# A change to a kernel

A Trainium2 kernel in raw Bass. Each change is traced through the code before it is run; then its result is given, and at the end why.

## The inputs

From the reference program:

~~~python
D_MODEL = 1024
BATCH = 1
SEQ = 1024
DEPTH = 1
GRID_W = 64
CTX_LEN = 256
EPS = 1e-6
NEG_INF = -1e30
ROPE_THETA = 10000.0
N_BRANCH = 3
BRANCH_WIDTH = 512
GDN_HEADS = 4
GDN_DK = 128
GDN_DV = 128
GDN_CHUNK = 64
GDN_CONV = 4
SWA_Q_HEADS = 8
SWA_KV_HEADS = 2
SWA_GROUP = SWA_Q_HEADS // SWA_KV_HEADS
SWA_HEAD_DIM = 64
SWA_WINDOW = 128
SWA_BLOCK = 128
LRU_WIDTH = 512
LRU_BLOCKS = 8
LRU_CONV = 4
LRU_C = 8.0
N_EXPERTS = 16
EXPERT_HIDDEN = 2048
EC_CAPACITY = 2
IN_SIZES = (GDN_HEADS * GDN_DK, GDN_HEADS * GDN_DK, GDN_HEADS * GDN_DV, GDN_HEADS * GDN_DV,
            2 * GDN_HEADS, 2 * GDN_HEADS,
            SWA_Q_HEADS * SWA_HEAD_DIM, SWA_KV_HEADS * SWA_HEAD_DIM, SWA_KV_HEADS * SWA_HEAD_DIM,
            LRU_WIDTH, LRU_WIDTH,
            N_BRANCH * D_MODEL)
IN_SPLITS = tuple(sum(IN_SIZES[:i + 1]) for i in range(len(IN_SIZES) - 1))
D_IN = sum(IN_SIZES)
kernel_name = 'hybrid_gdn_swa_rglru_ecmoe_prefix_dit'
F32 = jnp.float32
~~~

The reference program's inputs, by name, type and shape:

~~~text
x: float32 [1, 1024, 1024]
c: float32 [1, 1024]
ctx: float32 [1, 256, 1024]
c_ctx: float32 [1024]
w_ada: float32 [1, 1024, 6144]
b_ada: float32 [1, 6144]
norm1_g: float32 [1, 1024]
norm2_g: float32 [1, 1024]
w_in: float32 [1, 1024, 6928]
gdn_conv_w: float32 [1, 4, 1536]
gdn_a_log: float32 [1, 2, 4]
gdn_dt_bias: float32 [1, 2, 4]
gdn_onorm_g: float32 [1, 128]
swa_qnorm_g: float32 [1, 64]
swa_knorm_g: float32 [1, 64]
swa_sink: float32 [1, 8]
lru_conv_w: float32 [1, 4, 512]
lru_conv_b: float32 [1, 512]
lru_gate_w: float32 [1, 2, 2, 8, 64, 64]
lru_gate_b: float32 [1, 2, 2, 512]
lru_lambda: float32 [1, 2, 512]
w_branch: float32 [1, 3, 512, 1024]
w_out: float32 [1, 1024, 1024]
w_router: float32 [1, 1024, 16]
w_exp_gate: float32 [1, 16, 1024, 2048]
w_exp_up: float32 [1, 16, 1024, 2048]
w_exp_down: float32 [1, 16, 2048, 1024]
~~~

## The kernel

This version passes the check below. Parts that the changes do not touch are left out, as marked.

~~~python
from contextlib import ExitStack
import concourse.bass as bass
from concourse import mybir
from concourse.alu_op_type import AluOpType as ALU
ACT = mybir.ActivationFunctionType
F32 = mybir.dt.float32
U32 = mybir.dt.uint32
AX = mybir.AxisListType.X
P = 128
D = 1024
KD = D // P
SEQ, CTX = 1024, 256
CT, XT = CTX // P, SEQ // P
NT = CT + XT
TOK = CTX + SEQ
EPS = 1e-6
BIG = 1e30
GH, GC = 4, 64
W5 = 512
C5 = W5 // P
SH, SKV, HD = 8, 2, 64
NQK = SH + SKV
KEYS = 3 * P + CTX
NE, EH = 16, 2048
CAP = 2 * SEQ // NE
Q0, Z0, AB0, S0, XR0, Y0, G0 = 0, 1536, 2048, 2064, 2832, 3344, 3856
# ... lines 27 to 31 left out
    at, out = 0, {}
# ... lines 33 to 42 left out
        self.nc, self.io, self.ctx = nc, io, ctx
        self.ps = ctx.enter_context(nc.psum_tensor("ps", [P, 8, 512], F32))
# ... lines 45 to 49 left out
        self.hT = None
    def keep(self, name, shape, dt=F32):
        return self.ctx.enter_context(self.nc.sbuf_tensor(name, shape, dt))
    def sem(self, name):
        self.sems.append(self.nc.alloc_semaphore(name=name))
        return self.sems[-1]
# ... lines 56 to 72 left out
def adaln(core):
    nc, io, ps = core.nc, core.io, core.ps
    GW = 512
    NG = 6 * D // GW
    RING = 3
    s_par, s_ld, s_silu = core.sem("ada_params"), [core.sem(f"ada_w{i}") for i in range(RING)], core.sem("ada_silu")
    s_mm, s_ev, s_sc = core.sem("ada_mm"), core.sem("ada_evac"), core.sem("ada_scale")
# ... lines 80 to 85 left out
        block = ctx.enter_context(nc.Block())
        def load(sp, g, slot):
            sp.dma_start(w[:, slot], w_view[:, :, bass.ts(g, GW)]).then_inc(s_ld[slot], 16)
        @block.sync
        def _(sp):
            sp.dma_start(core.col[:], io["col"]).then_inc(s_par, 16)
            sp.dma_start(core.con[:], io["con"]).then_inc(s_par, 16)
            sp.dma_start(core.row[:], io["row"]).then_inc(s_par, 16)
            for slot in range(RING):
                load(sp, slot, slot)
            with sp.Fori(1, NG // RING) as i:
                for slot in range(RING):
                    sp.wait_ge(s_mm, RING * (i - 1) + slot + 1)
                    load(sp, RING * i + slot, slot)
        @block.scalar
        def _(act):
            act.wait_ge(s_par, 48)
            nc.scalar.activation(sc[:], cc, ACT.Silu).then_inc(s_silu, 1)
        @block.tensor
        def _(pe):
            pe.wait_ge(s_silu, 1)
            with pe.Fori(0, NG // RING) as i:
                for slot in range(RING):
                    pe.wait_ge(s_ld[slot], 16 * i + 16)
                    pe.wait_ge(s_ev, RING * i) if slot == 0 else None
                    for n in range(GW // P):
                        for k in range(KD):
                            mm = nc.tensor.matmul(ps[:, slot, 2 * n:2 * n + 2], w[:, slot, k, n * P:(n + 1) * P],
                                                  sc[:, k, :], start=(k == 0), stop=(k == KD - 1))
                    mm.then_inc(s_mm, 1)
# ... lines 116 to 132 left out
def norm1(core):
    nc, io, ps = core.nc, core.io, core.ps
    hT = core.hT
# ... lines 136 to 140 left out
    with ExitStack() as ctx:
# ... lines 142 to 146 left out
        block = ctx.enter_context(nc.Block())
# ... lines 148 to 153 left out
        def _(sp):
            def body(i, _, peeled):
                for j in range(2):
                    if not peeled:
                        sp.wait_ge(s_xn, 2 * (i - 1) + j + 1)
                    sp.dma_start(x[:, j, :], x_view[2 * i + j]).then_inc(s_ld[j], 16)
            rounds(sp, body)
        @block.scalar
        def _(act):
            def body(i, x_tiles, peeled):
# ... lines 164 to 182 left out
        def _(dve):
            def body(i, x_tiles, peeled):
# ... lines 185 to 205 left out
        def _(pe):
            def body(i, _, peeled):
                for j in range(2):
                    t = 2 * i + j
                    pe.wait_ge(s_xn, t + 1)
                    if not peeled:
                        pe.wait_ge(s_ea, 2 * (i - 1) + j + 1)
                        pe.wait_ge(s_ed, 2 * (i - 1) + j + 1)
                    for k in range(KD):
                        tr = nc.tensor.transpose(ps[:, 2 * j + k // H, (k % H) * P:(k % H + 1) * P],
                                                 xn[:, j, k * P:(k + 1) * P], ident)
                    tr.then_inc(s_tr, 1)
            rounds(pe, body)
class Serial:
    def __init__(self, eng, sem, base=0):
        self.eng, self.sem, self.base, self.n = eng, sem, base, 0
# ... lines 222 to 238 left out
    sp.dma_start(dst, core.io["w_in"].rearrange("(k p) n -> p k n", p=P)[:, :, col:col + width]).then_inc(sem, 16)
# ... lines 240 to 243 left out
def lru(core):
    nc, io, ps, hT = core.nc, core.io, core.ps, core.hT
    gy = core.branch[2]
    s_w = [core.sem(f"lru_w{i}") for i in range(2)]
    s_lgw, s_pad = core.sem("lru_gate_weights"), core.sem("lru_padding")
    s_mm, s_xr, s_gy = core.sem("lru_projected"), core.sem("lru_xr_kept"), core.sem("lru_gelu_kept")
# ... lines 250 to 254 left out
    with ExitStack() as ctx:
        def sb(name, shape):
            return ctx.enter_context(nc.sbuf_tensor(name, shape, F32))
# ... lines 258 to 262 left out
        R, I, T, S = (sb("lru_" + n, [P, 2, TOK]) for n in "RITS")
        iu = sb("lru_iu", [P, TOK])
        block = ctx.enter_context(nc.Block())
# ... lines 266 to 272 left out
        def _(sp):
            load_w_in(core, sp, w[:, 0], XR0, W5, s_w[0])
            load_w_in(core, sp, w[:, 1], Y0, W5, s_w[1])
            sp.dma_start(lgw[:].rearrange("p d g c n -> p (d g c n)"), io["lgw"]).then_inc(s_lgw, 16)
        @block.gpsimd
        def _(pool):
            nc.gpsimd.memset(xr[:, :, 0:2], 0.0)
            nc.gpsimd.memset(xr[:, :, 2 + CTX:5 + CTX], 0.0)
            nc.gpsimd.memset(xr[:, :, PADDED - 1:PADDED], 0.0).then_inc(s_pad, 1)
            for n, (c, d) in enumerate(UNITS):
                pool.wait_ge(s_ri, n + 1)
                pool.wait_ge(s_u, c + 1)
                if n:
                    pool.wait_ge(s_unit, n)
                for a, (at, num, _) in zip(u_of(c), ((0, CTX, 0), (CTX, SEQ, 0))):
                    op = nc.gpsimd.tensor_tensor(iu[:, at:at + num], I[:, d, at:at + num], a, ALU.mult)
                op.then_inc(s_iu, 1)
# ... lines 290 to 399 left out
PADK = P + SEQ + P
KEYCOLS = PADK + CTX
def swa_project(core, qT, kT, V):
    nc, io, ps, hT = core.nc, core.io, core.ps, core.hT
    flat = ps[:].rearrange("p b n -> p (b n)")
    s_w, s_zero, s_con = core.sem("swa_w"), core.sem("swa_zeroed"), core.sem("swa_tables")
    s_mm, s_v, s_sq, s_ss, s_rt, s_dve, s_rd = (core.sem("swap_" + n) for n in
                                          ("projected", "v_kept", "squares", "means", "roots", "dve_steps", "banks_read"))
    s_g, s_pp, s_rope, s_tr, s_ev = (core.sem("swap_" + n) for n in ("gained", "pool_products", "rotated", "transposed", "evacuated"))
    with ExitStack() as ctx:
        def sb(name, shape):
            return ctx.enter_context(nc.sbuf_tensor(name, shape, F32))
# ... lines 412 to 417 left out
        block = ctx.enter_context(nc.Block())
# ... lines 419 to 422 left out
        def heads(tile):
            return slice(NQ, NQK) if tile < CT else slice(0, NQK)
        def bank(tile):
            o = 1024 * (tile % 2)
            return flat[:, o:o + 768]
        @block.sync
        def _(sp):
            sp.dma_start(core.swa_con[:], io["swa_con"]).then_inc(s_con, 16)
            load_w_in(core, sp, w[:], S0, 768, s_w)
            sp.wait_ge(s_con, 16)
# ... lines 433 to 480 left out
        def _(act):
            def keep(n):
                act.wait_ge(s_tr, n + 1)
                o = 2048 + 1024 * (n % 2)
                if n >= CT:
                    nc.scalar.copy(qT[:, :, (n - CT) * P:(n - CT + 1) * P],
                                   flat[:, o:o + 512].rearrange("p (g q) -> p g q", g=4))
                at = PADK + n * P if n < CT else P + (n - CT) * P
                nc.scalar.copy(kT[:, at:at + P], flat[:, o + 512:o + 640]).then_inc(s_ev, 1)
# ... lines 490 to 540 left out
def swa_attend(core, qT, kT, V):
    nc, io, ps = core.nc, core.io, core.ps
# ... lines 543 to 547 left out
    with ExitStack() as ctx:
        def sb(name, shape):
            return ctx.enter_context(nc.sbuf_tensor(name, shape, F32))
        S = sb("swa_S", [P, 2, KEYS])
        pr = sb("swa_P", [P, 2, KEYS])
        PT = sb("swa_PT", [P, 2, 5, 4, P])
        sc = sb("swa_cols", [P, 2, 8])
        block = ctx.enter_context(nc.Block())
        mask = core.a("smask").rearrange("p (m s) -> p m s", m=3)
        sink = core.r("sink")
        JOBS = [(n, kv, g) for n in range(XT) for kv in range(SKV) for g in range(4)]
# ... lines 559 to 599 left out
        def _(dve):
# ... lines 601 to 611 left out
            for m, (n, kv, g) in enumerate(JOBS):
                b, o = m % 2, 1024 * (m % 2)
                kind = 0 if n == 0 else 2 if n == XT - 1 else 1
                slot = 2 * g + kv
# ... lines 616 to 627 left out
        def _(act):
# ... lines 629 to 636 left out
            for m, (n, kv, g) in enumerate(JOBS):
                b, slot = m % 2, 2 * g + kv
# ... lines 639 to 646 left out
def swa(core):
    core.branch[1] = core.keep("branch_swa", [P, C5, SEQ])
    with ExitStack() as ctx:
        def sb(name, shape):
            return ctx.enter_context(core.nc.sbuf_tensor(name, shape, F32))
        core.swa_con = sb("swa_tables_sb", [P, PSWA_N])
# ... lines 653 to 655 left out
class Gdn:
    def __init__(self, core, ctx):
        def sb(name, shape):
            return ctx.enter_context(core.nc.sbuf_tensor(name, shape, F32))
# ... lines 660 to 662 left out
def gdn_project(core, G):
    nc, io, ps, hT = core.nc, core.io, core.ps, core.hT
    flat = ps[:].rearrange("p b n -> p (b n)")
    GW = 256
    CH = 3 * C5
    s_w = [core.sem(f"gdn_w{i}") for i in range(2)]
    names = ("padded", "projected", "raw_kept", "conv", "silu", "by_tokens", "squares", "means", "roots", "dve_steps",
             "tok_kept", "turned_back", "turned_kept")
    s_pad, s_mm, s_raw, s_cv, s_si, s_tt, s_sq, s_ss, s_rt, s_dve, s_tk, s_tb, s_tbk = (core.sem("gdnp_" + n) for n in names)
    with ExitStack() as ctx:
        def sb(name, shape):
            return ctx.enter_context(nc.sbuf_tensor(name, shape, F32))
# ... lines 675 to 681 left out
        block = ctx.enter_context(nc.Block())
# ... lines 683 to 692 left out
        def _(sp):
            for n in range(CH * P // GW):
                if n >= 2:
                    sp.wait_ge(s_mm, 2 * (n - 1))
                load_w_in(core, sp, w[:, n % 2], Q0 + n * GW, GW, s_w[n % 2])
        @block.gpsimd
        def _(pool):
            for b in range(2):
                nc.gpsimd.memset(raw[:, b, 0:2], 0.0)
                nc.gpsimd.memset(raw[:, b, 2 + CTX:5 + CTX], 0.0)
                nc.gpsimd.memset(raw[:, b, PADDED - 1:PADDED], 0.0).then_inc(s_pad, 1)
# ... lines 704 to 803 left out
def gdn_gates(core, G):
    nc, io, ps, hT = core.nc, core.io, core.ps, core.hT
    s_w, s_ab, s_dve, s_x, s_z, s_be, s_g, s_sum, s_gb, s_e = (core.sem("gdng_" + n) for n in (
        "w", "projected", "dve_steps", "shifted", "exp", "beta", "decay", "summed", "sums_kept", "exps"))
    with ExitStack() as ctx:
        def sb(name, shape):
            return ctx.enter_context(nc.sbuf_tensor(name, shape, F32))
        w = sb("gdn_w_ab", [P, KD, 16])
        x, z, t1, t2, acc, ea = (sb("gdn_sp_" + n, [P, NT, 8]) for n in ("x", "z", "s", "q", "acc", "ea"))
        block = ctx.enter_context(nc.Block())
# ... lines 814 to 817 left out
        def _(sp):
            load_w_in(core, sp, w[:], AB0, 16, s_w)
        @block.tensor
        def _(pe):
            pe.wait_ge(s_w, 16)
            for t in range(NT):
                for k in range(KD):
                    mm = nc.tensor.matmul(ab[:, t, :], hT[:, k, t * P:(t + 1) * P], w[:, k, :],
                                          start=(k == 0), stop=(k == KD - 1))
            mm.then_inc(s_ab, 1)
            pe.wait_ge(s_g, 1)
            for d in range(2):
                nc.tensor.matmul(sums[:, :, 4 * d:4 * d + 4], core.k("tri128")[:, d * P:(d + 1) * P],
                                 G.g[:, :, 4 * d:4 * d + 4], start=True, stop=True)
            nc.tensor.matmul(total, core.k("blk"), G.g[:], start=True, stop=True).then_inc(s_sum, 1)
        @block.scalar
        def _(act):
            act.wait_ge(s_ab, 1)
            nc.scalar.activation(G.beta[:], ab[:, :, 8:16], ACT.Sigmoid).then_inc(s_be, 1)
            act.wait_ge(s_x, 1)
            nc.scalar.activation(z[:], x[:], ACT.Abs).then_inc(s_z, 1)
            act.wait_ge(s_z, 1)
            nc.scalar.activation(z[:], z[:], ACT.Exp, scale=-1.0).then_inc(s_z, 1)
            nc.scalar.activation(ea[:, 0, :], core.r("alog"), ACT.Exp).then_inc(s_z, 1)
            act.wait_ge(s_gb, 2)
            nc.scalar.activation(t1[:], G.gb[:], ACT.Exp).then_inc(s_e, 1)
            nc.scalar.activation(G.el[:], t2[:], ACT.Exp).then_inc(s_e, 1)
        @block.vector
        def _(dve):
# ... lines 847 to 855 left out
            dve.wait_ge(s_sum, 1)
            v.tensor_copy(G.gb[:], sums).then_inc(s_gb, 1)
            dve.wait_ge(s_gb, 1)
            v.tensor_tensor(t2[:], total, G.gb[:], ALU.subtract).then_inc(s_gb, 1)
            dve.wait_ge(s_e, 2)
# ... lines 861 to 867 stand in the diff
                 PT=LEVELS - 1, Pk=LEVELS - 1, X=LEVELS, powers=LEVELS, scaled=1, qe="latent", uw=1, w_kept=1, u_kept=1,
# ... lines 869 to 882 stand in the diff
        ident, ones = core.k("ident"), core.k("ones")
        tri, md, mdt, strict = (core.k(n).rearrange("p (d j) -> p d j", d=2) for n in ("tri", "md", "mdt", "strict"))
        HALF = [slice(0, GC), slice(GC, P)]
        def tile_of(s, d):
            return s if d == 0 else (CT - 1 - s if s < CT else NT + CT - 1 - s)
        def chunk(d, i):
            return i if d == 0 else 1 - i
        def wide(a):
            return a.unsqueeze(1).broadcast_to([P, GH, GC])
        def cols(a, t, d, n):
            return a[:, t, 4 * d:4 * d + 4].unsqueeze(2).broadcast_to([P, GH, n])
        def bank(d, b):
            return ps[:, 4 * d + b, :]
        def heads(a):
# ... lines 897 to 906 stand in the diff
                if s:
# ... lines 908 to 913 stand in the diff
                for c in BOTH:
                    t0 = t * P + GC * c
                    for hd in range(GH):
                        k = G.kT[:, hd, t0:t0 + GC]
                        mm = mmul(bank(d, 0)[HALF[c], 256 + GC * hd:256 + GC * hd + GC], k, k, start=True, stop=True)
                        if s >= CT:
                            mm = mmul(bank(d, 2)[HALF[c], GC * hd:GC * hd + GC], k, G.qT[:, hd, t0 - CTX:t0 - CTX + GC],
                                      start=True, stop=True)
                mm.then_inc(q["grams"], 1)
            def turn_A(s, d):
# ... lines 924 to 927 left out
                for c in BOTH:
                    for hd in range(GH):
                        mm = mmul(bank(d, 2)[HALF[c], GC * hd:GC * hd + GC], Pw[d][HALF[c], hd, :],
                                  ident[HALF[c], HALF[c]], start=True, stop=True)
                mm.then_inc(q["A_turned"], 1)
            def power(s, d, lev):
                q = S[d]
                if lev:
                    pe.wait_ge(q["Pk"], (LEVELS - 1) * s + lev)
                if lev < LEVELS - 1:
# ... lines 938 to 945 stand in the diff
                        if lev < LEVELS - 1:
                            mm = mmul(bank(d, 0)[HALF[c], at], XP[d][HALF[c], hd, 1, :], Pm, start=True, stop=True)
# ... lines 948 to 954 stand in the diff
                pe.wait_ge(q["X"], LEVELS * (s + 1))
                pe.wait_ge(q["scaled"], s + 1)
                pe.wait_ge(q["exp_rows"], s + 1)
                for c in BOTH:
# ... lines 959 to 965 stand in the diff
                if i == 0:
                    pe.wait_ge(q["w_kept"], s + 1)
                pe.wait_ge(q["state_kept"], 1 + 2 * s + i)
                for hd in range(GH):
                    mm = mmul(bank(d, 0)[HALF[c], P * hd:P * hd + P], wT[d][:, hd, HALF[c]], St[d][:, hd, :],
                              start=True, stop=True)
                mm.then_inc(q["ws"], 1)
            def scan_out(s, d, i):
                q, c = S[d], chunk(d, i)
# ... lines 975 to 977 left out
                for hd in range(GH):
                    mm = mmul(bank(d, 1)[:, P * hd:P * hd + P], ke[d][HALF[c], hd, :], vn[d][HALF[c], hd, :],
                              start=True, stop=True)
                mm.then_inc(q["state"], 1)
                if s >= CT:
                    if i == 0:
                        pe.wait_ge(q["qe"], s - CT + 1)
# ... lines 985 to 1009 stand in the diff
            step = Serial(dve, s_dve)
            def make_rows(s, d):
                if s:
                    dve.wait_ge(S[d]["grams"], s)
                v.tensor_tensor(rows[d][:], wide(tri[:, d, :]), cols(G.g, tile_of(s, d), d, GC), ALU.mult)                    .then_inc(S[d]["rows"], 1)
            def make_diffs(s, d):
                q, t = S[d], tile_of(s, d)
# ... lines 1017 to 1022 left out
            def make_A(s, d):
                q = S[d]
                dve.wait_ge(q["beta_mask"], s + 1)
                if s:
                    dve.wait_ge(q["powers"], LEVELS * s)
                v.tensor_tensor(Pw[d][:], heads(bank(d, 0)[:, 256:512]), bm[d][:], ALU.mult).then_inc(q["A"], 1)
                if s >= CT:
                    dve.wait_ge(q["exp_DT"], s - CT + 1)
                    v.tensor_tensor(QKD[d][:], heads(bank(d, 2)[:, 0:256]), DT[d][:], ALU.mult).then_inc(q["qkd"], 1)
            def first_X(s, d):
                q = S[d]
                dve.wait_ge(q["PT"], (LEVELS - 1) * s + 1)
                if s:
                    dve.wait_ge(q["uw"], s)
                v.scalar_tensor_tensor(XP[d][:, :, 0, :], XP[d][:, :, 1, :], -1.0, wide(core.k("ident64")),
                                       ALU.mult, ALU.add).then_inc(q["X"], 1)
            def next_X(s, d, lev):
# ... lines 1040 to 1047 stand in the diff
            def new_v(s, d, i):
                q, h = S[d], HALF[chunk(d, i)]
                dve.wait_ge(q["ws"], 2 * s + i + 1)
                dve.wait_ge(q["u_kept"], s + 1)
                v.tensor_tensor(flat(vn[d][h]), flat(u[d][h]), bank(d, 0)[h, :], ALU.subtract).then_inc(q["v_new"], 1)
            def new_state(s, d, i):
                q, c, t = S[d], chunk(d, i), tile_of(s, d)
                last = GC - 1 if d == 0 else 0
# ... lines 1056 to 1059 left out
                for hd in range(GH):
                    op = v.scalar_tensor_tensor(St[d][:, hd, :], St[d][:, hd, :], E[d][:, c, hd, last:last + 1],
                                                bank(d, 1)[:, P * hd:P * hd + P], ALU.mult, ALU.add)
                op.then_inc(q["state_kept"], 1)
                if s >= CT:
                    other = NT + CT - 1 - s
# ... lines 1066 to 1072 stand in the diff
                v.memset(St[d][:], 0.0).then_inc(S[d]["state_kept"], 1)
            for s in range(NT):
                for d in BOTH:
                    make_rows(s, d)
                for d in BOTH:
                    make_diffs(s, d)
                for d in BOTH:
# ... lines 1080 to 1093 left out
        def _(act):
            def exps(s, d):
                q = S[d]
                act.wait_ge(q["diffs"], s + 1)
                nc.scalar.activation(D[d][:], D[d][:], ACT.Exp, scale=-1.0).then_inc(q["exp_D"], 1)
# ... lines 1099 to 1102 left out
                if s > CT:
                    act.wait_ge(q["qe"], s - CT)
                nc.scalar.activation(E[d][:].rearrange("p c h j -> p (c h j)"), bank(d, 1), ACT.Exp).then_inc(q["exp_rows"], 1)
            def keep_PT(s, d, lev):
# ... lines 1107 to 1109 left out
                else:
                    act.wait_ge(q["powers"], LEVELS * s + lev)
                    if lev == 1:
                        act.wait_ge(q["X"], LEVELS * s + 1)
                nc.scalar.copy(XP[d][:, :, 1, :], heads(bank(d, 2)[:, 0:256])).then_inc(q["PT"], 1)
            def keep_P(s, d, lev):
                q = S[d]
                act.wait_ge(q["powers"], LEVELS * s + lev)
                nc.scalar.copy(Pw[d][:], heads(bank(d, 0)[:, 0:256])).then_inc(q["Pk"], 1)
# ... lines 1119 to 1137 stand in the diff
            tri_full = core.k("tri128").rearrange("p (d c j) -> p d c j", d=2, c=2)
            for s in range(NT):
                for d in BOTH:
                    q, t = S[d], tile_of(s, d)
                    if s:
                        pool.wait_ge(q["grams"], s)
                    for c in BOTH:
                        op = g.tensor_tensor(rows_full[d][:, c], wide(tri_full[:, d, c]), cols(G.g, t, d, GC), ALU.mult)
# ... lines 1146 to 1148 left out
                    g.tensor_tensor(bm[d][:], wide(strict[:, d, :]), cols(G.beta, t, d, GC), ALU.mult)                        .then_inc(q["strict_beta"], 1)
                for d in BOTH:
# ... lines 1151 to 1153 left out
                    g.tensor_tensor(bm[d][:], bm[d][:], D[d][:], ALU.mult).then_inc(q["beta_mask"], 1)
                for d in BOTH:
# ... lines 1156 to 1161 left out
                    g.tensor_tensor(ke[d][:], G.ktok[:, t], cols(G.el, t, d, P), ALU.mult).then_inc(q["scaled"], 1)
                if s < CT:
                    continue
                for d in BOTH:
# ... lines 1166 to 1170 left out
                    g.tensor_tensor(qe[d][:].rearrange("p h (c j) -> p h c j", c=2),
                                    G.qT[:, :, x:x + P].rearrange("p h (c j) -> p h c j", c=2),
                                    E[d][:].rearrange("p c h j -> p h c j"), ALU.mult).then_inc(q["qe"], 1)
def gdn_finish(core):
    nc, io, ps, hT = core.nc, core.io, core.ps, core.hT
    oT = core.branch[0]
    flat = ps[:].rearrange("p b n -> p (b n)")
    s_w, s_sq, s_ss, s_mean, s_rt, s_dve, s_dg, s_rows, s_mm, s_z, s_n, s_y = (core.sem("gdnf_" + n) for n in (
        "w", "squares", "sums", "means", "roots", "dve_steps", "diagonals", "rows", "projected", "silu", "normed", "done"))
    with ExitStack() as ctx:
        def sb(name, shape):
            return ctx.enter_context(nc.sbuf_tensor(name, shape, F32))
# ... lines 1183 to 1187 left out
        block = ctx.enter_context(nc.Block())
        sums = ps[:, 7, 0:XT * GH].rearrange("p (t h) -> p t h", h=GH)
        @block.sync
        def _(sp):
            load_w_in(core, sp, w[:], Z0, W5, s_w)
        @block.tensor
        def _(pe):
# ... lines 1195 to 1200 left out
            pe.wait_ge(s_w, 16)
            for n in range(2 * C5):
                c, half = divmod(n, 2)
# ... lines 1204 to 1208 left out
                mm.then_inc(s_mm, 1)
# ... lines 1210 to 1215 left out
        def _(act):
            nc.scalar.activation(sq[:], oT[:], ACT.Square).then_inc(s_sq, 1)
            act.wait_ge(s_mean, 1)
            nc.scalar.activation(st[:, 1], st[:, 0], ACT.Sqrt).then_inc(s_rt, 1)
            for n in range(2 * C5):
                c, half = divmod(n, 2)
                act.wait_ge(s_mm, n + 1)
                nc.scalar.activation(zs[:, c, 512 * half:512 * half + 512], ps[:, n % 3, :], ACT.Silu).then_inc(s_z, 1)
        @block.vector
        def _(dve):
# ... lines 1226 to 1231 left out
            for t in range(XT):
                if t >= 2:
                    dve.wait_ge(s_rows, t - 1)
                v.tensor_tensor(diag[:, t % 2], core.k("ident").unsqueeze(1).broadcast_to([P, GH, P]),
                                st[:, 2, t, :].unsqueeze(2).broadcast_to([P, GH, P]), ALU.mult).then_inc(s_dg, 1)
# ... lines 1237 to 1242 left out
            v.tensor_tensor(oT[:], oT[:], zs[:], ALU.mult).then_inc(s_y, 1)
            dve.wait_ge(s_y, 1)
def gdn(core, dump=None):
# ... lines 1246 to 1255 left out
def dump_many(core, parts):
    nc = core.nc
    s = nc.alloc_semaphore(name="dumped")
    with nc.Block() as block:
        @block.sync
        def _(sp):
            for at, ap in parts:
                n = 1
                for m in ap.shape[1:]:
                    n *= m
                names = "abcd"[:len(ap.shape) - 1]
                src = ap.rearrange(f"p {' '.join(names)} -> p ({' '.join(names)})") if len(names) > 1 else ap
# ... lines 1268 to 1309 stand in the diff
            with pe.Fori(1, KD // 2) as i:
# ... lines 1311 to 1327 stand in the diff
            with dve.Fori(0, KD // 2) as i:
                step = Serial(dve, s_dve, 4 * i)
# ... lines 1330 to 1342 stand in the diff
    s_dve, s_dg, s_mm, s_cp = (core.sem("rows_" + n) for n in ("dve_steps", "diagonals", "spread", "kept"))
    with ExitStack() as ctx:
        diag = ctx.enter_context(nc.sbuf_tensor("rows_diag", [P, 2, 4, P], F32))
        sc2 = ctx.enter_context(nc.sbuf_tensor("rows_scale2", [P, KD], F32))
        block = ctx.enter_context(nc.Block())
        mods = core.mods
        cols = (mods[:, 2 * KD:3 * KD, 0], sc2[:], mods[:, 3 * KD:4 * KD, 0], mods[:, 5 * KD:6 * KD, 0])
        JOBS = [(r, q) for r in range(4) for q in range(2)]
        @block.vector
        def _(dve):
            v = nc.vector
            step = Serial(dve, s_dve)
            step(v.scalar_tensor_tensor(sc2[:], mods[:, 4 * KD:5 * KD, 0], 1.0, core.c("n2"), ALU.add, ALU.mult))
            for n, (r, q) in enumerate(JOBS):
                if n >= 2:
                    dve.wait_ge(s_mm, n - 1)
                v.tensor_tensor(diag[:, n % 2], core.k("ident").unsqueeze(1).broadcast_to([P, 4, P]),
                                cols[r][:, 4 * q:4 * q + 4].unsqueeze(2).broadcast_to([P, 4, P]), ALU.mult).then_inc(s_dg, 1)
        @block.tensor
        def _(pe):
            for n, (r, q) in enumerate(JOBS):
                pe.wait_ge(s_dg, n + 1)
                nc.tensor.matmul(ps[:, n, :], core.k("ones"), diag[:, n % 2].rearrange("p a b -> p (a b)"),
                                 start=True, stop=True).then_inc(s_mm, 1)
        @block.scalar
        def _(act):
            for n, (r, q) in enumerate(JOBS):
                act.wait_ge(s_mm, n + 1)
                row = rows[:, r, :] if r < 3 else core.moe_gain[:]
                nc.scalar.copy(row[:, 512 * q:512 * q + 512], ps[:, n, :]).then_inc(s_cp, 1)
            act.wait_ge(s_cp, len(JOBS))
def project_out(core, mixT, rows, affT, h2_dram):
    nc, io, ps = core.nc, core.io, core.ps
    s_w, s_x, s_o, s_h = core.sem("out_w"), [core.sem(f"out_x_in{i}") for i in range(2)], \
        [core.sem(f"out_stored{i}") for i in range(2)], [core.sem(f"h2_stored{i}") for i in range(2)]
    names = ("projected", "x1", "squares", "means", "roots", "dve_steps", "h2", "turned", "turned_kept", "logits", "max",
             "exps", "probs", "probs_turned", "aff_kept", "bank_read")
    s_mm, s_x1, s_sq, s_ss, s_rt, s_dve, s_h2, s_tr, s_tk, s_lg, s_mx, s_ex, s_pr, s_pt, s_ak, s_br = (core.sem("out_" + n) for n in names)
    with ExitStack() as ctx:
        def sb(name, shape):
            return ctx.enter_context(nc.sbuf_tensor(name, shape, F32))
# ... lines 1384 to 1389 left out
        block = ctx.enter_context(nc.Block())
# ... lines 1391 to 1394 left out
        def _(sp):
            sp.dma_start(w[:], io["w_out"].rearrange("(k p) n -> p k n", p=P)).then_inc(s_w, 16)
            sp.dma_start(wr[:], io["w_router"].rearrange("(k p) n -> p k n", p=P)).then_inc(s_w, 16)
# ... lines 1398 to 1502 left out
def choose(core, affT, idx, gate):
    nc, ps = core.nc, core.ps
    ROUNDS = CAP // 8
    s_dve, s_sel, s_tr, s_end = (core.sem("topk_" + n) for n in ("steps", "chosen", "turned", "kept"))
    with ExitStack() as ctx:
        best = ctx.enter_context(nc.sbuf_tensor("topk_best", [NE, CAP], F32))
        at = ctx.enter_context(nc.sbuf_tensor("topk_at", [NE, CAP], U32))
        at_f = ctx.enter_context(nc.sbuf_tensor("topk_at_f", [NE, CAP], F32))
        block = ctx.enter_context(nc.Block())
# ... lines 1512 to 1526 left out
        def _(pe):
            pe.wait_ge(s_sel, 1)
            nc.tensor.transpose(ps[:, 0, 0:NE], at_f[:], core.k("ident")[0:NE, 0:NE])
            nc.tensor.transpose(ps[:, 0, 64:64 + NE], best[:], core.k("ident")[0:NE, 0:NE]).then_inc(s_tr, 1)
def experts(core, idx, gate, h2_dram):
    nc, io, ps = core.nc, core.io, core.ps
    PIECES_E, RING, FN = 12, 6, EH // 512
    s_w = [core.sem(f"moe_w{i}") for i in range(RING)]
# ... lines 1535 to 1538 left out
    with ExitStack() as ctx:
        def sb(name, shape, dt=F32):
            return ctx.enter_context(nc.sbuf_tensor(name, shape, dt))
# ... lines 1542 to 1544 left out
        si, hid, hT = sb("moe_silu_sb", [P, 2, 512]), sb("moe_hidden_sb", [P, 2, 512]), sb("moe_hiddenT", [P, FN, 4, P])
        y = sb("moe_y_sb", [P, 2, D])
        block = ctx.enter_context(nc.Block())
# ... lines 1548 to 1551 left out
        def _(sp):
            def load(e, j):
                sp.dma_start(w[:, j % RING, :], pieces[e, j]).then_inc(s_w[j % RING], 16)
# ... lines 1555 to 1584 left out
        def _(pe):
# ... lines 1586 to 1589 left out
            def body(i, peeled):
                for b in range(2):
# ... lines 1592 to 1608 left out
                    for n in range(FN):
                        if not (peeled and b == 0 and n < 2):
                            pe.wait_ge(s_hid, FN * e + n - 1)
                        for u in range(2):
                            j = 2 * n + u
                            pe.wait_ge(s_w[j % RING], 16 * (2 * e + j // RING + 1))
# ... lines 1615 to 1620 left out
                    for n in range(FN):
                        j = 2 * FN + n
                        pe.wait_ge(s_w[j % RING], 16 * (2 * e + j // RING + 1))
# ... lines 1624 to 1637 left out
        def _(act):
            def body(i, peeled):
                for b in range(2):
                    e = 2 * i + b
                    act.wait_ge(s_xt, e + 1)
                    nc.scalar.copy(xT[:, b].rearrange("p k t -> p (k t)"), ps[:, 4:6, :].rearrange("p b n -> p (b n)")).then_inc(s_xk, 1)
                    for n in range(FN + 1):
# ... lines 1645 to 1649 left out
                        if n:
# ... lines 1651 to 1653 left out
                            nc.scalar.copy(hT[:, n - 1].rearrange("p f t -> p (f t)"), ps[:, 4 + (n - 1) % 2, :]).then_inc(s_hk, 1)
# ... lines 1655 to 1658 left out
        def _(dve):
            v = nc.vector
            def body(i, peeled):
                for b in range(2):
# ... lines 1663 to 1673 left out
                    v.scalar_tensor_tensor(y[:, b, :], ps[:, 6:8, :].rearrange("p b n -> p (b n)"), gcur[:, b:b + 1],
                                           core.moe_gain[:], ALU.mult, ALU.mult).then_inc(s_y, 1)
# ... lines 1676 to 1678 left out
def tail(core, dump):
    nc = core.nc
    h2_dram = nc.dram_tensor("h2_rows", [SEQ, D], F32, kind="Internal").ap()
    with ExitStack() as ctx:
        def sb(name, shape, dt=F32):
            return ctx.enter_context(nc.sbuf_tensor(name, shape, dt))
        mixT = sb("mixT", [P, KD, SEQ])
        core.phase(merge, mixT)
        rows = sb("mod_rows_sb", [P, 3, D])
        core.phase(mod_rows, rows)
        if dump == "mixT":
            return dump_sbuf(core, mixT[:].rearrange("p a b -> p (a b)"))
        core.phase(project_out, mixT, rows, core.affT, h2_dram)
    if dump == "x1":
        return
    return h2_dram
# ... lines 1695 to 1702 stand in the diff
        with ExitStack() as mixers:
            core.ctx = mixers
            core.hT = core.keep("hT", [P, KD, TOK])
            core.phase(norm1)
            core.branch = [core.keep("branch_gdn", [P, C5, SEQ]), None, None]
            if dump in (None, "gdn", "gdnp", "x1"):
# ... lines 1709 to 1726 left out
def dump_sbuf(core, ap):
    nc = core.nc
    s = nc.alloc_semaphore(name="dumped")
    with nc.Block() as block:
        @block.sync
        def _(sp):
            sp.dma_start(core.io["out"], ap).then_inc(s, 16)
            sp.wait_ge(s, 16)
def host_arrays(i):
# ... lines 1736 to 1767 left out
    for kind in range(3):
# ... lines 1769 to 1773 left out
    by_tile = lambda v: v.reshape(XT, P, 32).transpose(1, 0, 2).reshape(P, -1)
    con = dict(ident=np.eye(P), ones=np.ones((P, P)), ident64=lo == j, blk=same, tri128=tri128, tri=tri, md=md, mdt=mdt,
               strict=strict, smask=np.concatenate(sm, 1), cos=by_tile(np.cos(ang)), sin=by_tile(np.sin(ang)))
    swa_con = np.concatenate([np.asarray(con[n], f) for n in PSWA], axis=1)
    con = np.concatenate([np.asarray(con[n], f) for n in PCON], axis=1)
    gw = g["lru_gate_w"][0]
    lgw = np.zeros((P, 2, 2, C5, P), f)
    for b in range(8):
# ... lines 1782 to 1788 stand in the diff
    wg, wu, wd = g["w_exp_gate"][0], g["w_exp_up"][0], g["w_exp_down"][0]
    pieces = np.empty((NE, 12, P, 4096), f)
    for q in range(4):
        for u, a in enumerate((wg, wu)):
            pieces[:, 2 * q + u] = a[:, :, 512 * q:512 * q + 512].reshape(NE, KD, P, 512).transpose(0, 2, 1, 3).reshape(NE, P, -1)
        pieces[:, 8 + q] = wd[:, 512 * q:512 * q + 512].reshape(NE, 4, P, D).transpose(0, 2, 1, 3).reshape(NE, P, -1)
# ... lines 1795 to 1799 left out
def kernel(**inputs):
# ... lines 1801 to 1805 left out
    io = {n: nc.dram_tensor(n, a.shape, F32, kind="ExternalInput").ap() for n, a in arrays.items()}
    io["out"] = nc.dram_tensor("out", [SEQ, D], F32, kind="ExternalOutput").ap()
# ... lines 1808 to 1810 left out
~~~

## The check

Each version is built for the chip and then run in the instruction-level simulator with its race detector on. The run must end, and the outputs must be finite and agree with the reference within bounds. A version can fail by a data race, a semaphore race, a deadlock, NaN or inf, wrong values, a read of memory that it has not written, or a refusal by the build. The simulator fills memory that was never written with NaN and refuses most reads of bytes that still belong to an earlier tile.

## Change 1, to the kernel above

~~~diff
--- before.py
+++ after.py
@@ -861,7 +861,7 @@
             dve.wait_ge(s_be, 1)
             step(v.tensor_tensor(G.bg[:], G.beta[:], t1[:], ALU.mult))
 def gdn_scan(core, G):
-    nc, ps = core.nc, core.ps
+    nc, io, ps, hT = core.nc, core.io, core.ps, core.hT
     oT = core.branch[0]
     LEVELS = 6
     names = dict(rows=1, rows_full=1, grams=1, diffs=1, exp_D=1, exp_DT="latent", exp_rows=1, beta_mask=1, A=1, qkd="latent", A_turned=1,
@@ -869,14 +869,22 @@
                  ws=2, v_new=2, o="2 latent", state=2, state_kept="1 + 2", o_kept="2 latent", strict_beta=1)
     S = [{n: core.sem(f"gdns_{n}{d}") for n in names} for d in range(2)]
     s_dve = core.sem("gdns_dve_steps")
+    GROUPS, FILL, STAGES = 3 * KD, 3, 13
+    JOBS = 2 * GROUPS
+    s_gw, s_gst = [core.sem(f"gate_w{i}") for i in range(2)], [core.sem(f"gate_stored{i}") for i in range(2)]
+    s_gmm, s_gcp = core.sem("gate_multiplied"), core.sem("gate_copied")
     with ExitStack() as ctx:
+        gw0 = ctx.enter_context(nc.sbuf_tensor("gate_w_sb", [P, KD, P], F32))
+        gw = (gw0[:], core.late[:, 1, :].rearrange("p (k n) -> p k n", k=KD))
+        gl = core.late[:, 0, :].rearrange("p (b t) -> p b t", b=2)
         def sb(name, shape):
             return [ctx.enter_context(nc.sbuf_tensor(f"gdns_{name}{d}", shape, F32)) for d in range(2)]
         rows, D, DT, bm = (sb(n, [P, GH, GC]) for n in ("rows", "D", "DT", "bm"))
         diff = rows
         QKD, Pw = sb("QKDT", [P, GH, GC]), sb("P", [P, GH, GC])
         XP = sb("XP", [P, GH, 2, GC])
-        kbg, ke, vb, u, vn, St, wT, qe = (sb(n, [P, GH, P]) for n in ("kbg", "ke", "vb", "u", "vn", "S", "wT", "qe"))
+        kbg, ke, vb, u, St, wT, qe = (sb(n, [P, GH, P]) for n in ("kbg", "ke", "vb", "u", "S", "wT", "qe"))
+        vn = u
         rows_full = sb("rows_full", [P, 2, GH, GC])
         E = sb("E", [P, 2, GH, GC])
         block = ctx.enter_context(nc.Block())
@@ -897,10 +905,46 @@
             return a.rearrange("p (h j) -> p h j", h=GH)
         def flat(a):
             return a.rearrange("p h e -> p (h e)")
+        def right(hd):
+            return slice(4 * GC + GC * hd, 5 * GC + GC * hd)
         BOTH = range(2)
+        def last_place(job):
+            return (KD * job + KD - 1) // FILL
+        def jobs_between(a, b):
+            return [j for j in range(JOBS) if a <= last_place(j) < b]
+        @block.sync
+        def _(sp):
+            def load(g, slot):
+                sp.dma_start(gw[slot], io["w_gates"][g].rearrange("p (k n) -> p k n", k=KD)).then_inc(s_gw[slot], 16)
+            def store(i, j):
+                sp.wait_ge(s_gcp, 12 * i + j + 1)
+                sp.dma_start(core.gate_dram[2 * i + j // 6, j % 2, :, (j // 2) % 3, :], gl[:, j % 2, :])\
+                    .then_inc(s_gst[j % 2], 16)
+            load(0, 0)
+            load(1, 1)
+            for i in range(GROUPS // 6):
+                for j in range(12):
+                    store(i, j)
+                    if j % 2 and 6 * i + j // 2 + 2 < GROUPS:
+                        load(6 * i + j // 2 + 2, (j // 2) % 2)
+            for b in BOTH:
+                sp.wait_ge(s_gst[b], 16 * GROUPS)
         @block.tensor
         def _(pe):
             mmul = nc.tensor.matmul
+            def fill(s, stage):
+                place = STAGES * s + stage
+                for n in range(FILL * place, min(FILL * place + FILL, JOBS * KD)):
+                    job, k = divmod(n, KD)
+                    g, half = divmod(job, 2)
+                    if k == 0 and half == 0:
+                        pe.wait_ge(s_gw[g % 2], 16 * (g // 2 + 1))
+                    if k == 0 and job >= 2:
+                        pe.wait_ge(s_gcp, job - 1)
+                    mm = mmul(ps[:, 3 + 4 * half, :], gw[g % 2][:, k, :], hT[:, k, CTX + 512 * half:CTX + 512 * half + 512],
+                              start=(k == 0), stop=(k == KD - 1))
+                    if k == KD - 1:
+                        mm.then_inc(s_gmm, 1)
             def grams(s, d):
                 q, t = S[d], tile_of(s, d)
                 pe.wait_ge(q["rows"], s + 1)
@@ -908,6 +952,8 @@
                     pe.wait_ge(q["v_new"], 2 * s)
                     pe.wait_ge(q["state_kept"], 1 + 2 * s)
                     pe.wait_ge(q["w_kept"], s)
+                if s > CT:
+                    pe.wait_ge(q["o_kept"], 2 * (s - CT))
                 mmul(bank(d, 0)[:, 0:256], core.k("blk"), flat(rows[d][:]), start=True, stop=True)
                 pe.wait_ge(q["rows_full"], s + 1)
                 mmul(bank(d, 1), ones, rows_full[d][:].rearrange("p c h j -> p (c h j)"), start=True, stop=True)
@@ -938,8 +984,6 @@
                     pe.wait_ge(q["PT"], (LEVELS - 1) * s + lev + 1)
                 if lev:
                     pe.wait_ge(q["X"], LEVELS * s + lev)
-                if lev == 1 and s > CT:
-                    pe.wait_ge(q["o_kept"], 2 * (s - CT))
                 for c in BOTH:
                     for hd in range(GH):
                         at, Pm = slice(GC * hd, GC * hd + GC), Pw[d][HALF[c], hd, :]
@@ -948,7 +992,7 @@
                         if lev < LEVELS - 2:
                             mm = mmul(bank(d, 2)[HALF[c], at], Pm, XP[d][HALF[c], hd, 1, :], start=True, stop=True)
                         if lev:
-                            mm = mmul(bank(d, 3)[HALF[c], at], Pm, XP[d][HALF[c], hd, 0, :], start=True, stop=True)
+                            mm = mmul(bank(d, 2)[HALF[c], right(hd)], Pm, XP[d][HALF[c], hd, 0, :], start=True, stop=True)
                 mm.then_inc(q["powers"], 1)
             def uw(s, d):
                 q = S[d]
@@ -959,7 +1003,7 @@
                     for hd in range(GH):
                         X = XP[d][HALF[c], hd, 0, :]
                         mmul(bank(d, 1)[HALF[c], P * hd:P * hd + P], X, vb[d][HALF[c], hd, :], start=True, stop=True)
-                        mm = mmul(bank(d, 2 + c)[:, GC * hd:GC * hd + GC], kbg[d][HALF[c], hd, :], X, start=True, stop=True)
+                        mm = mmul(bank(d, 2 - 2 * c)[:, GC * hd:GC * hd + GC], kbg[d][HALF[c], hd, :], X, start=True, stop=True)
                 mm.then_inc(q["uw"], 1)
             def scan_ws(s, d, i):
                 q, c = S[d], chunk(d, i)
@@ -985,25 +1029,31 @@
                     else:
                         pe.wait_ge(q["o_kept"], 2 * (s - CT) + 1)
                     for hd in range(GH):
-                        o = bank(d, 3)[:, GC * hd:GC * hd + GC]
+                        o = bank(d, 2)[:, right(hd)]
                         mmul(o, St[d][:, hd, :], qe[d][:, hd, HALF[c]], start=True, stop=False)
                         mm = mmul(o, vn[d][HALF[c], hd, :], QKD[d][HALF[c], hd, :], start=False, stop=True)
                     mm.then_inc(q["o"], 1)
             for s in range(NT):
                 for d in BOTH:
                     grams(s, d)
+                fill(s, 0)
                 for d in BOTH:
                     turn_A(s, d)
+                fill(s, 1)
                 for lev in range(LEVELS):
                     for d in BOTH:
                         power(s, d, lev)
+                    fill(s, 2 + lev)
                 for d in BOTH:
                     uw(s, d)
+                fill(s, 8)
                 for i in BOTH:
                     for d in BOTH:
                         scan_ws(s, d, i)
+                    fill(s, 9 + 2 * i)
                     for d in BOTH:
                         scan_out(s, d, i)
+                    fill(s, 10 + 2 * i)
         @block.vector
         def _(dve):
             v = nc.vector
@@ -1040,8 +1090,10 @@
                 q = S[d]
                 dve.wait_ge(q["powers"], LEVELS * s + lev + 1)
                 dve.wait_ge(q["X"], LEVELS * s + lev)
+                if lev < LEVELS - 1:
+                    dve.wait_ge(q["PT"], (LEVELS - 1) * s + lev + 1)
                 v.tensor_tensor(XP[d][:, :, 0, :], XP[d][:, :, 0, :],
-                                heads(bank(d, 3)[:, 0:256]), ALU.add).then_inc(q["X"], 1)
+                                heads(bank(d, 2)[:, 256:512]), ALU.add).then_inc(q["X"], 1)
             def keep_u(s, d):
                 dve.wait_ge(S[d]["uw"], s + 1)
                 v.tensor_copy(flat(u[d][:]), bank(d, 1)).then_inc(S[d]["u_kept"], 1)
@@ -1066,7 +1118,7 @@
                     if other < s:
                         dve.wait_ge(S[1 - d]["o_kept"], 2 * (other - CT) + 2)
                     x = (t - CT) * P + GC * c
-                    v.tensor_tensor(oT[:, :, x:x + GC], oT[:, :, x:x + GC], heads(bank(d, 3)[:, 0:256]),
+                    v.tensor_tensor(oT[:, :, x:x + GC], oT[:, :, x:x + GC], heads(bank(d, 2)[:, 256:512]),
                                     ALU.add).then_inc(q["o_kept"], 1)
             step(v.memset(oT[:], 0.0))
             for d in BOTH:
@@ -1119,19 +1171,28 @@
             def keep_w(s, d):
                 act.wait_ge(S[d]["uw"], s + 1)
                 nc.scalar.copy(wT[d][:, :, 0:GC], heads(bank(d, 2)[:, 0:256]))
-                nc.scalar.copy(wT[d][:, :, GC:P], heads(bank(d, 3)[:, 0:256])).then_inc(S[d]["w_kept"], 1)
+                nc.scalar.copy(wT[d][:, :, GC:P], heads(bank(d, 0)[:, 0:256])).then_inc(S[d]["w_kept"], 1)
+            def copy_gates(s, a, b):
+                for j in jobs_between(STAGES * s + a, STAGES * s + b):
+                    act.wait_ge(s_gmm, j + 1)
+                    if j >= 2:
+                        act.wait_ge(s_gst[j % 2], 16 * (j // 2))
+                    nc.scalar.copy(gl[:, j % 2, :], ps[:, 3 + 4 * (j % 2), :]).then_inc(s_gcp, 1)
             for s in range(NT):
                 for d in BOTH:
                     exps(s, d)
                 for d in BOTH:
                     keep_PT(s, d, 0)
+                copy_gates(s, 0, 1)
                 for lev in range(1, LEVELS):
                     for d in BOTH:
                         keep_P(s, d, lev)
                         if lev < LEVELS - 1:
                             keep_PT(s, d, lev)
+                    copy_gates(s, lev, lev + 1)
                 for d in BOTH:
                     keep_w(s, d)
+                copy_gates(s, LEVELS, STAGES)
         @block.gpsimd
         def _(pool):
             g = nc.gpsimd
@@ -1268,42 +1329,42 @@
                 sp.dma_start(core.io["out"][:, at:at + n], src).then_inc(s, 16)
             sp.wait_ge(s, 16 * len(parts))
 def merge(core, mixT):
-    nc, io, ps, hT = core.nc, core.io, core.ps, core.hT
-    s_w = [core.sem(f"mix_w{i}") for i in range(2)]
+    nc, io, ps = core.nc, core.io, core.ps
+    s_w, s_gl = [core.sem(f"mix_w{i}") for i in range(2)], [core.sem(f"mix_logits{i}") for i in range(2)]
     s_mm, s_sg, s_dve, s_m, s_sum = (core.sem("mix_" + n) for n in ("multiplied", "sigmoids", "dve_steps", "banks_read", "summed"))
     with ExitStack() as ctx:
         def sb(name, shape):
             return ctx.enter_context(nc.sbuf_tensor(name, shape, F32))
-        wg = sb("mix_w_gates", [P, 2, KD, 3, P])
         wb = sb("mix_w_branch", [P, 2, 3, C5, P])
-        sg = sb("mix_sigmoids", [P, 3, 512])
+        sg = sb("mix_sigmoids", [P, 2, 3, 512])
         block = ctx.enter_context(nc.Block())
         @block.sync
         def _(sp):
-            def load(c, b):
-                sp.dma_start(wg[:, b].rearrange("p k i n -> p (k i n)"), io["w_gates"][c]).then_inc(s_w[b], 16)
-                sp.dma_start(wb[:, b].rearrange("p i k n -> p (i k n)"), io["w_mix"][c]).then_inc(s_w[b], 16)
-            for b in range(2):
-                load(b, b)
+            def body(i, first):
+                for b in range(2):
+                    if not first:
+                        sp.wait_ge(s_mm, 4 * (i - 1) + 2 * b + 2)
+                    sp.dma_start(wb[:, b].rearrange("p i k n -> p (i k n)"), io["w_mix"][2 * i + b]).then_inc(s_w[b], 16)
+                    for half in range(2):
+                        if not (first and b == 0):
+                            sp.wait_ge(s_sum, 4 * i + 2 * b + half - 1)
+                        sp.dma_start(sg[:, half].rearrange("p g t -> p (g t)"),
+                                     core.gate_dram[2 * i + b, half].rearrange("p g t -> p (g t)")).then_inc(s_gl[half], 16)
+            body(0, True)
             with sp.Fori(1, KD // 2) as i:
-                for b in range(2):
-                    sp.wait_ge(s_mm, 4 * (i - 1) + 2 * b + 2)
-                    load(2 * i + b, b)
+                body(i, False)
         @block.tensor
         def _(pe):
             def body(i, first):
                 for b in range(2):
-                    pe.wait_ge(s_w[b], 32 * i + 32)
+                    pe.wait_ge(s_w[b], 16 * i + 16)
                     for half in range(2):
-                        t0 = 512 * half
-                        if not (first and b == 0 and half == 0):
-                            pe.wait_ge(s_m, 4 * i + 2 * b + half)
+                        if not (first and b == 0):
+                            pe.wait_ge(s_m, 4 * i + 2 * b + half - 1)
                         for g in range(3):
-                            for k in range(KD):
-                                nc.tensor.matmul(ps[:, g, :], wg[:, b, k, g, :], hT[:, k, CTX + t0:CTX + t0 + 512],
-                                                 start=(k == 0), stop=(k == KD - 1))
                             for k in range(C5):
-                                mm = nc.tensor.matmul(ps[:, 3 + g, :], wb[:, b, g, k, :], core.branch[g][:, k, t0:t0 + 512],
+                                mm = nc.tensor.matmul(ps[:, 3 * half + g, :], wb[:, b, g, k, :],
+                                                      core.branch[g][:, k, 512 * half:512 * half + 512],
                                                       start=(k == 0), stop=(k == C5 - 1))
                         mm.then_inc(s_mm, 1)
             body(0, True)
@@ -1311,17 +1372,10 @@
                 body(i, False)
         @block.scalar
         def _(act):
-            def body(i, first):
+            with act.Fori(0, KD // 2) as i:
                 for j in range(4):
-                    act.wait_ge(s_mm, 4 * i + j + 1)
-                    if not (first and j == 0):
-                        act.wait_ge(s_sum, 4 * i + j)
-                    for g in range(3):
-                        a = nc.scalar.activation(sg[:, g, :], ps[:, g, :], ACT.Sigmoid)
-                    a.then_inc(s_sg, 1)
-            body(0, True)
-            with act.Fori(1, KD // 2) as i:
-                body(i, False)
+                    act.wait_ge(s_gl[j % 2], 32 * i + 16 * (j // 2) + 16)
+                    nc.scalar.activation(sg[:, j % 2], sg[:, j % 2], ACT.Sigmoid).then_inc(s_sg, 1)
         @block.vector
         def _(dve):
             v = nc.vector
@@ -1330,13 +1384,12 @@
                 for b in range(2):
                     for half in range(2):
                         dve.wait_ge(s_sg, 4 * i + 2 * b + half + 1)
-                        for g in range(2):
-                            v.tensor_tensor(sg[:, g, :], sg[:, g, :], ps[:, 3 + g, :], ALU.mult)
-                        v.tensor_tensor(sg[:, 2, :], sg[:, 2, :], ps[:, 5, :], ALU.mult).then_inc(s_m, 1)
+                        dve.wait_ge(s_mm, 4 * i + 2 * b + half + 1)
+                        v.tensor_tensor(sg[:, half], sg[:, half], ps[:, 3 * half:3 * half + 3, :], ALU.mult).then_inc(s_m, 1)
                         dve.wait_ge(s_m, 4 * i + 2 * b + half + 1)
-                        step(v.tensor_tensor(sg[:, 0, :], sg[:, 0, :], sg[:, 1, :], ALU.add))
+                        step(v.tensor_tensor(sg[:, half, 0, :], sg[:, half, 0, :], sg[:, half, 1, :], ALU.add))
                         v.tensor_tensor(mixT[:, bass.ds(2 * i + b, 1), 512 * half:512 * half + 512].rearrange("p a t -> p (a t)"),
-                                        sg[:, 0, :], sg[:, 2, :], ALU.add).then_inc(s_sum, 1)
+                                        sg[:, half, 0, :], sg[:, half, 2, :], ALU.add).then_inc(s_sum, 1)
 ROWS = ("mix_gain", "scale2", "shift2", "moe_gain")
 def mod_rows(core, rows):
     nc, ps = core.nc, core.ps
@@ -1695,8 +1748,9 @@
 def program(nc, io, upto=99, dump=None):
     with ExitStack() as whole:
         core = Core(nc, io, whole)
-        core.moe_gain = core.keep("moe_gain_row", [P, D])
-        core.affT = core.keep("affT", [NE, SEQ])
+        core.late = core.keep("gain_and_affinities", [P, 2, D])
+        core.moe_gain, core.affT = core.late[:, 0, :], core.late[0:NE, 1, :]
+        core.gate_dram = nc.dram_tensor("gate_logits", [KD, 2, P, 3, 512], F32, kind="Internal").ap()
         idx, gate = core.keep("expert_tokens", [P, NE], U32), core.keep("expert_gates", [P, NE])
         if dump != "moe_only":
             core.phase(adaln)
@@ -1782,7 +1836,7 @@
         o = 64 * (b % 2)
         lgw[o:o + 64, :, :, b // 2, o:o + 64] = gw[:, :, b].transpose(2, 0, 1, 3)
     w_in = g["w_in"][0]
-    w_gates = w_in[:, G0:].reshape(KD, P, 3, KD, P).transpose(3, 1, 0, 2, 4).reshape(KD, P, -1)
+    w_gates = w_in[:, G0:].reshape(KD, P, 3, KD, P).transpose(3, 2, 1, 0, 4).reshape(3 * KD, P, -1)
     wb = g["w_branch"][0].copy()
     wb[1] = wb[1].reshape(2, 4, HD, D).transpose(1, 0, 2, 3).reshape(W5, D)
     w_mix = wb.reshape(3, C5, P, KD, P).transpose(3, 2, 0, 1, 4).reshape(KD, P, -1)
~~~

### Trace

1. The hunks in order.
   - gdn_scan header: adds `io`, `hT`, GROUPS=24, FILL=3, STAGES=13, JOBS=48, semaphores s_gw[2], s_gst[2], s_gmm, s_gcp; `gw0`, and `gw[1]`, `gl` as views of `core.late`; `vn = u`.
   - Sync block: loads, stores. PE: `fill` uses banks 3 and 7.
   - grams: o_kept wait moved there. power: X product moves from bank 3 to bank 2 columns 256:512. uw: c=1 moves from bank 3 to bank 0. scan_out: o in bank 2 right.
   - DVE next_X adds a PT wait and reads bank 2; new_state reads bank 2 right. ACT keep_w reads bank 0; copy_gates.
   - merge: rewritten around DRAM logits. program: `late`, `gate_dram`. host: w_gates relaid.

2. Fill arithmetic. NT=10, STAGES=13 gives 130 places × 3 = 390 slots; JOBS*KD = 384, so all jobs issue. Stages called: 0, 1, 2..7, 8, 9, 10, 11, 12, that is 13 in rising order. last_place(j) = (8j+7)//3: j=0 gives 2, j=47 gives 127, inside 130. ACT takes ranges a..b covering 0, 1..5, then 6..12, so every job is copied once, in order.

3. Fill waits. Job j≥2 waits s_gcp ≥ j-1, so job j-2 has been copied from the same bank. Weight g waits s_gw[g%2] ≥ 16(g//2+1). Load g+2 issues after store job 2g+1 (`j % 2`), whose wait s_gcp ≥ 2g+2 implies both jobs of group g have finished. Index: i=0, j=1 gives load 2 into slot 0; j=3 gives load 3 into slot (3//2)%2=1. Since 6i is even, parity holds. Last load is 23, as `< GROUPS`.
   Can two loads on one s_gw be in flight? Load g+2 follows completion of load g, because its matmuls waited for it. Thus no early count.

4. Store semaphore. Copy j waits s_gst[j%2] ≥ 16*(j//2), meaning stores j-2, j-4... all done. Two stores on one semaphore in flight: store j needs copy j, which needs store j-2 complete. Closed. End waits 16*24 per buffer: each parity has 24 jobs. Correct.

5. Can the interleaving deadlock? ACT at copy_gates(s,0,1) waits for jobs with last_place equal to 13s, such as s=1: 13 → 8j+7 in 39..41 → j=4 (39). PE issues that in fill(1,0), after grams(1), before turn_A. PE's fill wait for a job start: slots at place p start job j, needing s_gcp ≥ j-1, copy of job j-2, whose last place is about 5 1/3 places earlier.
   - Hardest case: at PE fill(s, 2+lev) ACT is behind. In ACT, copies of places 6..12 come after keep_w(s), which needs uw(s), issued after stage 7. If PE in stages ≤7 needs a copy of a job that ended at place ≥6 of the same s, it would hang. Job j starts at slot 8j; job j-2 ended at slot 8j-9, so its place is at least 3 before (9/3=3). Starting place 7 can therefore need a place of 4; the copy for lev 4 is reached after keep_P(4) (powers, lev 3's product). Place 4 is before it. Stage 8 needs place 5, copied in ACT at lev=5 after keep_P(5), which needs powers of lev 4 (stage 6). Fine.
   - Stage 9..12 can need 6..9: after keep_w, which needs uw, issued before fill 8. Fine. Stage 0..2 of s+1 needs 10..12 of s: copied before ACT's exps(s+1). Copy of place 12 waits for PE reaching it. PE scan stages need state_kept, v_new, qe, and w_kept; ACT supplies w_kept before these copies. qe needs exp_rows, issued earlier. PE's scan does not await ACT items of s+1. Fine.
   - Stage 3 of s needs place 0, copied by ACT after keep_PT(s,0), which needs A_turned, before stage 1. Stages 4..7 need 1..4. ACT's `copy_gates(s, lev, lev+1)` waits for place lev, issued in PE after power lev-2. Fine. Through SP: copy j needs store j-2, which SP issues after its own s_gcp. SP's order is loads and stores ascending. Fine.

6. Is `core.late` really idle during the scan? moe_gain and affT are written in mod_rows, project_out, later. gate stores wait before the block ends. `gw[1]` is late[:,1,:], 1024 columns = KD*128; `gl` is late[:,0,:], 2×512. Disjoint. Later affT = late[0:NE,1,:] with D=SEQ=1024, shape [16,1024], same as before. These become APs rather than handles: `core.moe_gain[:]` on an AP and `row[:, ...]` slice fine. SBUF: vn removed (2×2 KiB) and gw0 added 4 KiB, net nil.

7. `vn = u`. new_v writes `flat(vn[d][h])` = u[h] - ws, in place at equal addresses. Half h of u is read only in this new_v. keep_u(s+1) overwrites u, waiting uw(s+1); PE issued that after scan_out(s), and matmuls complete in order per the Trainium skill's TensorE page. u_kept(s) is waited for. Rows h only are changed, so the second half is intact. Closed.

8. Bank 2 layout. Can the right half's moved write meet a reader? Bank sharing is by bank × quadrant. power(lev) writes bank 2 left and right; readers: ACT keep_PT (left), DVE next_X (right). DVE/ACT pair: next_X(lev) waits PT ≥ 5s+lev+1, so keep_PT(lev) is done; for lev<5. PT levels are 0..4; keep_PT(lev) for lev 1..4 runs. For lev=5, no keep_PT. But power writes left only if lev < LEVELS-2=4, i.e. 0..3; turn_A gives PT 0, power(lev) gives PT lev+1.
   So PT(lev) reads bank 2 after powers ≥ 6s+lev, the output of power(lev-1). next_X(lev) waits powers ≥ 6s+lev+1. PT(lev) precedes power(lev). Is next_X(lev)'s partner then PT(lev+1), which waits only powers ≥ 6s+lev+1, the same event?

9. Correcting the pairing: at power(lev) completion, ACT runs keep_P(lev+1) and keep_PT(lev+1) (reading bank 2 left), DVE runs next_X(lev) (reading bank 2 right). The PT count after keep_PT(lev') is 5s+lev'+1. next_X(lev) waiting 5s+lev+1 would then cover only keep_PT(lev).   The ACT loop gives keep_PT(0) → 5s+1 and keep_PT(lev) → 5s+lev+1. power(lev) itself already waits 5s+lev+1, so the added DVE wait is met before `powers` reaches 6s+lev+1. For lev 1, 2, 3, next_X(lev) and keep_PT(lev+1) are thus unordered readers of one bank, at disjoint columns (256:512 and 0:256).
   Values are unaffected: XP[..0..] and XP[..1..] are disjoint, and power(lev+1) awaits both X and PT before rewriting. The Trainium skill's PSUM page says that ScalarE-read with VectorE-read on one bank × quadrant raises a collision when they overlap in time. In issue order, ACT runs keep_P(lev+1) on bank 0 first, while DVE's read is ready as soon as powers and X are. That separates them in the usual timing but orders nothing. Whether the detector reports two reads is not in the printed text. This place stays open.

10. PE writes against readers. power(lev) right awaits X ≥ 6s+lev, so next_X(lev-1) has read. uw awaits X ≥ 6(s+1), so next_X(5) is done; its bank 0 write follows keep_P(5), since power(5) waited Pk. scan_ws(i=0) awaits w_kept before overwriting bank 0. scan_out's right half of bank 2 comes after w_kept too. For s>CT, grams awaits both o_kept reads of step s-1, before writing bank 2; at s=CT no o exists yet. For i=1, scan_out awaits 2(s-CT)+1.
    Accumulation: o is opened and closed per head, alone in bank 2. Fill groups stay open across stages but own banks 3 and 7, so no start clears their bits.

11. DRAM layout. Store goes to [2i+j//6, j%2, :, (j//2)%3]; group 6i+j//2 is c=group//3, gate=group%3. Host transpose (3,2,1,0,4) yields [c, gate, p, k, n] as 24 rows of K×N. They match, and `rearrange("p (k n)")` fits.

12. merge, job J=4i+2b+half. PE waits s_m ≥ J-1, so job J-2's banks 3*half..+2 were read. SP waits s_sum ≥ J-1 before refilling sg[half], so job J-2 is summed, and both its reads are past. ACT: s_gl[half] ≥ 32i+16b+16; with one load in flight per half this is exact. DVE waits s_sg and s_mm ≥ J+1; one PSUM input, 3×512, is legal. s_w[b] is now one DMA, 16i+16. First trip: J=0,1 skip waits; J=2 waits 1. Last: J=15 waits 14. wb reload awaits s_mm 4(i-1)+2b+2, both halves done. SP order: a load of sg needs s_sum, whose producer needs only earlier loads. No cycle.

13. Forecast. The fill schedule, buffer aliases, DRAM order and merge close. The riskiest new access is the shared bank 2: against TensorE it is closed by `pe.wait_ge(q["X"], ...)`, `q["PT"]`, `w_kept` and the `o_kept` waits, the moved one and scan_out's own. What remains is a read beside a read at disjoint columns, usually apart in time, carrying no data hazard. A pass is somewhat likelier; a bank-conflict report is the main alternative.

Verdict before the run: it passes the check (chance of passing: 60 in 100).

### Result

The version failed with a data race.

~~~text
PsumBankConflict: PSUM bank conflict (core 0): DVE READ(ps) and the earlier Activation READ(ps) both use PSUM bank 2, partitions 0-31, and nothing orders them: the earlier instruction is Activation instruction #155 and engine DVE is only synchronized with Activation instructions through #151.
Prior Instruction I-7877 : ACT TensorCopy wait:S[gdns_powers0]>=2 out=[dt.float32@gdns_XP0_set+64:[[512, 128], [128, 4], [1, 64]]] in=[dt.float32@ps_set+1024:[[4096, 128], [1, 256]]]  update:S[gdns_PT0]++1
Current Instruction I-6711 : DVE TensorTensor wait:S[gdns_PT0]>=2 out=[dt.float32@gdns_XP0_set:[[512, 128], [128, 4], [1, 64]]] in=[dt.float32@gdns_XP0_set:[[512, 128], [128, 4], [1, 64]], dt.float32@ps_set+1280:[[4096, 128], [1, 256]]] op=AluOpType.add  update:S[gdns_X0]++1
  F
~~~

## Trying a fix

Step 9 found this fault. `gdns_powers0>=2` marks `keep_PT(0, 0, 2)`; DVE's `gdns_PT0>=2` is `next_X` at level 1. Its wait needs level + 2, capped at `LEVELS - 1`, the last count of a step; levels 1, 2 and 3 share the fault.

~~~diff
--- before.py
+++ after.py
@@ -1092,5 +1092,5 @@
                 dve.wait_ge(q["X"], LEVELS * s + lev)
                 if lev < LEVELS - 1:
-                    dve.wait_ge(q["PT"], (LEVELS - 1) * s + lev + 1)
+                    dve.wait_ge(q["PT"], (LEVELS - 1) * s + min(lev + 2, LEVELS - 1))
                 v.tensor_tensor(XP[d][:, :, 0, :], XP[d][:, :, 0, :],
                                 heads(bank(d, 2)[:, 256:512]), ALU.add).then_inc(q["X"], 1)
~~~

The DVE read now follows the ACT read released by the same `powers` count. The next ACT read of that bank follows `power(lev + 1)`, which awaits `X`, so both directions are ordered. `keep_PT(lev + 1)` never waits for `next_X(lev)`, and the gate copies ahead of it need only fills already issued, so no cycle appears. The main risk is a fault in the rewritten merge or the later gate work that the early stop hid. Chance of passing: 84 in 100.

The patched version passed the check.

The run confirms the patch under the race detector; it was not run on a chip. It cures the fault by adding the missing order at levels 1 to 3. At level 4 the cap leaves the wait as it was, a count that `power` has already awaited. The gate copies need more than the fills that the try names: `copy_gates` also waits for earlier stores through `s_gst`, but those wait only for earlier gate copies, so the conclusion holds. That no cycle appears also rests on the order in which DVE calls `next_X`, which stands in left-out lines; the run ended without a deadlock. What is given up is the overlap of the two reads of the shared bank; the bank move, the gate fills and the new merge stay.

## Why change 1 failed

The Trainium skill's PSUM page decides the case: two engines in one bank and quadrant at once collide, reads against reads and disjoint columns included. Before the change the X product lay in `bank(d, 3)`, which ACT read only in `keep_w`, after `uw` had awaited the last X and before the next step's `grams`, which awaited `w_kept`, so no ACT read of that bank could meet `next_X`.

A chip run (not run) could be harmed: the page measured ScalarE-read against VectorE-read raising `PSUM_COLLISION`, with wrong data mostly returned, when they overlap.

The trace in hindsight. Step 9 found the exact pair, "unordered readers of one bank, at disjoint columns", then left it open. It quoted the skill's PSUM page yet rested on "usual timing", which no line or page supports. It also left detection of two reads as unknown. The check's text does not name PSUM bank conflicts, so that was a fair statement of what is printed, but the page gives reads against reads as a collision, and the missing order should have been counted as a fault.

Step 13 then called this "carrying no data hazard", which contradicts that page: colliding readers mostly get wrong data. The same holds for step 9's "Values are unaffected". Applying the bank and quadrant rule to the missing order would have pointed to a failure before the run.

Step 5 gives two distances for job j-2. "About 5 1/3 places" is wrong: its last slot is 8j-9 against a start at 8j, so 9 slots, or 3 places, as the same step says later. Its conclusion used the 3.

The trace left no other place open, and the patched version passed with one wait count changed.

To carry over. When a change packs two products into one PSUM bank, pair every access to that bank by one engine with every access by another engine in the same quadrant, and compute which instruction each wait count covers; disjoint columns and two reads do not excuse a missing order.
